# A change to a kernel

A Trainium2 kernel in Tile. Each change is traced through the code before it is run; then its result is given, and at the end why.

## The inputs

From the reference program:

~~~python
D_MODEL = 1024
BATCH = 1
SEQ = 1024
DEPTH = 1
A_HEADS = 8
A_HEAD_DIM = 64
A_QK = A_HEADS * 2 * A_HEAD_DIM
A_V = A_HEADS * 2 * A_HEAD_DIM
Q_BLOCK = 128
M_HEADS = 4
M_INNER = D_MODEL
M_HEAD_DIM = M_INNER // M_HEADS
CONV_WIDTH = 4
CHUNK = 64
NUM_BUCKETS = 32
MAX_DISTANCE = 128
D_FF = 4 * D_MODEL
N_IN = 2 * A_QK + A_V + 4 * M_INNER + 2 * M_HEADS + 2 * D_MODEL
EPS = 1e-6
kernel_name = "hybrid_diffattn_mlstm_gated_block"
_drawn_inputs = setup_inputs
def setup_inputs(seed: int = 0) -> dict:
    key = jax.random.key(seed)
    ks = jax.random.split(key, 24)
    nrm = lambda k, shape, sc: jax.random.normal(k, shape, jnp.float32) * sc
    gain = lambda k, shape: 1.0 + 0.02 * jax.random.normal(k, shape, jnp.float32)
    return {
        "x": nrm(ks[0], (BATCH, SEQ, D_MODEL), 1.0),
        "c": nrm(ks[1], (BATCH, D_MODEL), 1.0),
        "w_ada": nrm(ks[2], (DEPTH, D_MODEL, 6 * D_MODEL), 0.5 * D_MODEL ** -0.5),
        "b_ada": nrm(ks[3], (DEPTH, 6 * D_MODEL), 0.02),
        "norm_mix_g": gain(ks[4], (DEPTH, D_MODEL)),
        "norm_ffn_g": gain(ks[5], (DEPTH, D_MODEL)),
        "w_in": nrm(ks[6], (DEPTH, D_MODEL, N_IN), D_MODEL ** -0.5),
        "b_igate": nrm(ks[7], (DEPTH, M_HEADS), 0.1),
        "b_fgate": jnp.linspace(3.0, 6.0, M_HEADS, dtype=jnp.float32)[None, :] + nrm(ks[8], (DEPTH, M_HEADS), 0.1),
        "qn_g": gain(ks[9], (DEPTH, A_HEAD_DIM)),
        "kn_g": gain(ks[10], (DEPTH, A_HEAD_DIM)),
        "lam_qk": nrm(ks[11], (DEPTH, 4, A_HEAD_DIM), 0.1),
        "subln_g": gain(ks[12], (DEPTH, 2 * A_HEAD_DIM)),
        "rel_table": nrm(ks[13], (NUM_BUCKETS, A_HEADS), 0.5),
        "conv_w": nrm(ks[14], (DEPTH, CONV_WIDTH, 2 * M_INNER), CONV_WIDTH ** -0.5),
        "conv_b": nrm(ks[15], (DEPTH, 2 * M_INNER), 0.02),
        "mhn_g": gain(ks[16], (DEPTH, M_HEAD_DIM)),
        "w_a": nrm(ks[17], (DEPTH, A_V, D_MODEL), A_V ** -0.5),
        "w_m": nrm(ks[18], (DEPTH, M_INNER, D_MODEL), M_INNER ** -0.5),
        "w_out": nrm(ks[19], (DEPTH, D_MODEL, D_MODEL), D_MODEL ** -0.5),
        "w_ff1": nrm(ks[20], (DEPTH, D_MODEL, D_FF), D_MODEL ** -0.5),
        "w_ff2": nrm(ks[21], (DEPTH, D_FF, D_MODEL), D_FF ** -0.5),
    }
def setup_inputs(seed=0):
    import zlib
    import numpy as np
    out = dict(_drawn_inputs(seed))
    spreads = {}
    factors = {'norm_mix_g': 8.0,
     'norm_ffn_g': 6.206,
     'b_igate': 64.0,
     'qn_g': 8.0,
     'kn_g': 8.0,
     'lam_qk': 6.873,
     'subln_g': 32.024,
     'rel_table': 2.852,
     'conv_b': 64.0,
     'mhn_g': 34.288}
    for name, (base, spread) in spreads.items():
        noise = np.random.default_rng([zlib.crc32(name.encode()), seed]).standard_normal(out[name].shape)
        drawn = base * np.exp(spread * noise) if base else spread * noise
        out[name] = __import__('jax').numpy.asarray(drawn.astype(out[name].dtype))
    for name, factor in factors.items():
        out[name] = (out[name] * factor).astype(out[name].dtype)
    return out
~~~

## The kernel

This version passes the check below. Parts that the changes do not touch are left out, as marked.

~~~python
import math
from contextlib import ExitStack
import concourse.bass as bass
import concourse.tile as tile
from concourse import mybir
from concourse._compat import with_exitstack
F32 = mybir.dt.float32
F32R = mybir.dt.float32r
BF16 = mybir.dt.bfloat16
AF = mybir.ActivationFunctionType
ALU = mybir.AluOpType
AX = mybir.AxisListType
PSUM = bass.MemoryType.PSUM
DRAM = bass.MemoryType.DRAM
P = 128
S = 1024
D = 1024
NT = S // P
KT = D // P
AH = 8
MH = 4
DFF = 4096
# ... lines 23 to 37 left out
):
    nc = tc.nc
    x2 = x[0]
    out2 = out[0]
    cp = ctx.enter_context(tc.tile_pool(name="cp", bufs=1))
    dp = ctx.enter_context(tc.tile_pool(name="dp", bufs=1, space=DRAM))
    wp = ctx.enter_context(tc.tile_pool(name="wp", bufs=2))
    xp = ctx.enter_context(tc.tile_pool(name="xp", bufs=4))
    sp = ctx.enter_context(tc.tile_pool(name="sp", bufs=1))
    pp = ctx.enter_context(tc.tile_pool(name="pp", bufs=1, space=PSUM))
    BUFS = {"v": 4, "r": 8, "e": 4, "u": 2, "b": 2, "f": 5, "m": 4}
    def wt(tag, shape, name, dt=F32):
        return sp.tile(shape, dt, name=name, tag=tag, bufs=BUFS[tag])
    def bank(tag, name):
        return pp.tile([P, 512], F32, name=name, tag=tag, bufs={"mm": 2, "pa": 3, "pb": 3}[tag])
# ... lines 53 to 57 left out
    xn_d = dp.tile([S, D], F32, name="xn_d")
# ... lines 59 to 67 left out
    class Params:
        def __init__(self, name, n):
            self.n, self.r = n, 0
            self.rows = wt("u", [n, P], name + "r")
            self.cols = cp.tile([P, n], F32, name=name)
        def add(self, src, n):
            r = self.r
            pin(nc.sync.dma_start(self.rows[r:r + n, 0:src.shape[-1]], src))
            self.r += n
            return self.cols[:, r:r + n]
        def turn(self):
            tp = bank("pb", "tp")
# ... lines 80 to 90 left out
    shf = cp.tile([P, 2, KT], F32, name="shf")
    gsf = cp.tile([P, KT], F32, name="gsf")
# ... lines 93 to 97 left out
    at = cp.tile([P, 3, 2, MH], F32, name="at")
    dec = cp.tile([P, 2, MH], F32, name="dec")
    turn = [0]
    def split_lo(dst, src, hi, pool=None):
        if pool is None:
            turn[0] += 1
            pool = turn[0] % 2
        return (nc.gpsimd if pool else nc.vector).tensor_tensor(dst, src, hi.bitcast(F32), op=ALU.subtract)
    def load_w(parts, n, pool=None, factor=None):
        hi = wp.tile([P, 2048], F32R, name="w_hi", tag="wh")
        lo = wp.tile([P, 2048], F32R, name="w_lo", tag="wl")
        for q, (src, sel) in enumerate(parts):
            st = wp.tile([P, 1024], F32, name="w_st", tag="ws", bufs=2)
            m = src.shape[1]
            nc.sync.dma_start(st.rearrange("p (n c) -> p n c", n=m), src)
            sv = st.rearrange("p (n c) -> p n c", n=m)
            if factor is not None:
                nc.vector.tensor_tensor(sv, sv, factor(q), op=ALU.mult)
            hv, lv = (sel(t.rearrange("p (n c) -> p n c", n=n)) for t in (hi, lo))
            nc.scalar.activation(hv, sv, AF.Copy)
            split_lo(lv, sv, hv, pool)
        return tuple(t.rearrange("p (n c) -> p n c", n=n) for t in (hi, lo))
    def rows_of(n):
        return [(lambda v, q=q: v[:, q * n // 2:(q + 1) * n // 2, :]) for q in range(2)]
    def load_cols(w, c0, pool=None, factor=None):
        src = w[:, c0:c0 + 256].rearrange("(k p) c -> p k c", p=P)
        return load_w([(f(src), f) for f in rows_of(KT)], KT, pool, factor)
    def mm3(o, ah, al, bh, bl, first, last):
        nc.tensor.matmul(o, lhsT=ah, rhs=bh, start=first, stop=False)
        nc.tensor.matmul(o, lhsT=ah, rhs=bl, start=False, stop=False)
        nc.tensor.matmul(o, lhsT=al, rhs=bh, start=False, stop=last)
    class ActX:
        def __init__(self, name):
            self.t = [[xp.tile([P, 4, S], F32R, name=f"{name}{r}{i}", tag="x") for i in range(2)] for r in range(2)]
        def at(self, k, t0, n):
            return tuple(self.t[r][k // 4][:, k % 4, t0:t0 + n] for r in range(2))
    class ActY:
        def __init__(self, name):
            self.h = [wt("r", [P, S], f"{name}h{k}", F32R) for k in range(8)]
            self.l = [wt("v" if k < 4 else "e", [P, S], f"{name}l{k}", F32R) for k in range(8)]
        def at(self, k, t0, n):
            return self.h[k][:, t0:t0 + n], self.l[k][:, t0:t0 + n]
# ... lines 140 to 151 left out
    def proj_tok(a, w, o, j):
        for k in range(KT):
            ah, al = a.at(k, j * P, P)
            mm3(o, ah, al, w[0][:, k, :], w[1][:, k, :], k == 0, k == KT - 1)
    def proj_feat(a, w, o, c0, t0, n=512):
        for k in range(KT):
            bh, bl = a.at(k, t0, n)
            mm3(o, w[0][:, k, c0:c0 + P], w[1][:, k, c0:c0 + P], bh, bl, k == 0, k == KT - 1)
    def feat_steps(a, get_w, c0, t0, tag, out):
        box = []
        def step(q):
            if not q:
                box.append(bank(tag, "ps"))
            w = get_w()
            for k in range(q * KT // 2, (q + 1) * KT // 2):
                bh, bl = a.at(k, t0, 512)
                mm3(box[0], w[0][:, k, c0:c0 + P], w[1][:, k, c0:c0 + P], bh, bl, k == 0, k == KT - 1)
            if q == 2 - 1:
                out(box[0])
        return [lambda q=q: step(q) for q in range(2)]
    def tok_steps(a, get_w, j, tag, out):
        box = []
        def step(t, q):
            if not box:
                box.append(bank(tag, "ps"))
            w = get_w()
            for k in range(q * KT // 1, (q + 1) * KT // 1):
                ah, al = a.at(k, (j + t) * P, P)
                mm3(box[0][:, t * 256:(t + 1) * 256], ah, al, w[0][:, k, :], w[1][:, k, :], k == 0, k == KT - 1)
            if t and q == 1 - 1:
                out(box[0])
        return [lambda t=t, q=q: step(t, q) for t in range(2) for q in range(1)]
    def once(load):
        box = []
        def get():
            if not box:
                box.append(load())
            return box[0]
        return get
    def rsqrt(dst, src, n, scale):
        nc.vector.tensor_scalar(dst, src, scale, EPS, op0=ALU.mult, op1=ALU.add)
        nc.gpsimd.tensor_tensor(dst, dst, nhalf[:, 0:n], op=ALU.pow)
    def rsqrt_newton(dst, src, n, scale):
        nt = cp.tile([P, 2, 16], F32, name="nt", tag="nt", bufs=2)
        aa, tt = nt[:, 0, 0:n], nt[:, 1, 0:n]
        nc.vector.tensor_scalar(aa, src, scale, EPS, op0=ALU.mult, op1=ALU.add)
        nc.scalar.activation(dst, aa, AF.Ln)
        nc.scalar.activation(dst, dst, AF.Exp, scale=-0.5)
        nc.vector.tensor_tensor(tt, dst, dst, op=ALU.mult)
        nc.vector.scalar_tensor_tensor(tt, tt, -0.5, aa, op0=ALU.mult, op1=ALU.mult)
        nc.vector.scalar_tensor_tensor(dst, tt, 1.5, dst, op0=ALU.add, op1=ALU.mult)
    def run(steps):
        for f in steps:
            f()
    def weave(main, filler):
        done = 0
        for i, f in enumerate(main):
            f()
            want = (i + 1) * len(filler) // len(main)
            run(filler[done:want])
            done = want
# ... lines 213 to 222 left out
    xs, tps = {}, {}
    def x_square(j):
        xt = xs[j] = wt("v", [P, D], "xt")
        nc.sync.dma_start(xt, x2[j * P:(j + 1) * P, :])
        jk = wt("f", [P, D], "jk", BF16)
        pin(nc.scalar.activation(jk, xt, AF.Square, accum_out=ssx[:, j:j + 1]))
# ... lines 229 to 232 left out
    def x_turn(j):
        xt = xs.pop(j)
# ... lines 235 to 239 left out
        for q, tp in enumerate(tps.pop(j)):
# ... lines 241 to 243 left out
    def load_mod(q, j):
        wa = wt("e", [P, 2, 512], "wa")
        src = w_ada[0, j * P:(j + 1) * P, 0:2048].rearrange("p (s c) -> p s c", s=2)
# ... lines 247 to 261 left out
    def modulate(q):
# ... lines 263 to 275 left out
        def step(n):
            m, k = n // 2, n % 2 * 2
            v = xT[q][m][:, k:k + 2, :]
            for i in range(2):
                kk = q * 4 + k + i
                vi, g, b = v[:, i, :], gsc[:, kk:kk + 1], shg[:, 0, kk:kk + 1]
                if q:
                    pin(nc.vector.tensor_scalar(vi, vi, g, b, op0=ALU.mult, op1=ALU.add))
                else:
                    pin(nc.scalar.activation(vi, vi, AF.Identity, bias=b, scale=g))
            hh, hl = (hT.t[r][q][:, k:k + 2, m * 256:(m + 1) * 256] for r in range(2))
            pin(nc.scalar.activation(hh, v, AF.Copy))
            run(rest[-1:])
            rest.append(lambda: pin(split_lo(hl, v, hh, n % 2 > 0)))
            if n == 7:
                run(rest[-1:])
        return [lambda n=n: step(n) for n in range(8)]
    gb = cp.tile([P, 8], F32, name="gb")
    def first_unit(mos, wgs):
# ... lines 295 to 297 left out
        def half(q, js=range(NT)):
            ks = range(q * 4, q * 4 + 4)
            for j in js:
# ... lines 301 to 310 left out
                if j % 4 == 3:
                    for k in ks:
                        b = hT.at(k, (j // 4) * 512, 512)
                        nc.tensor.matmul(
                            gps[j // 4][0:16, :], lhsT=wgs[:, k, :], rhs=b[0], start=k == 0, stop=False,
                            skip_group_check=True,
                        )
                        nc.tensor.matmul(
                            gps[j // 4][0:8, :], lhsT=wgs[:, k, 0:8], rhs=b[1], start=False, stop=k == KT - 1,
                            skip_group_check=True,
# ... lines 321 to 327 left out
    def ml_gates(gps):
# ... lines 329 to 332 left out
        tp = bank("pa", "tp")
# ... lines 334 to 351 left out
        for q in range(2):
            tp = bank("pb", "tp")
# ... lines 354 to 369 left out
        tp = bank("pb", "tp")
# ... lines 371 to 382 left out
        cs, tot, end = ll[:, 0], ll[:, 1], ll[:, 2]
        nc.vector.tensor_tensor(cold, cold, cs, op=ALU.subtract)
# ... lines 385 to 397 left out
    def ada_unit(u):
        c0 = 2048 + u * 256
        box = []
        def gather():
            ac = cp.tile([P, 256], F32, name="ac", tag="ac", bufs=1)
            box.append(ac)
            src = w_ada[0][:, c0:c0 + 256].rearrange("(k p) c -> p k c", p=P)
            for q in range(2):
                st = wp.tile([P, 1024], F32, name="w_st", tag="ws", bufs=2)
# ... lines 407 to 416 left out
        def total():
            ac = box[0]
# ... lines 419 to 426 left out
            else:
# ... lines 428 to 431 left out
                s0 = (u - 4) * 2
# ... lines 433 to 437 left out
    def gate_unit(i):
        dst = (sga_d, sgm_d)[i // 4]
# ... lines 440 to 446 left out
            feat_steps(hT, get_w, t * P, t0, "mm", lambda ps, t=t, t0=t0: out(ps, t, t0))
            for t in range(2) for t0 in (0, 512)
        ), [])
    def ml_v(h, vts):
        w = []
        def step(jj):
            if not w:
                w.append(next_w())
            ps = bank("mm", "vps")
            for t in range(2):
                proj_tok(hT, w[0], ps[:, t * 256:(t + 1) * 256], jj * 2 + t)
            vt = wt("v", [P, 2, 2, 258], "vt", F32R)
            psv = ps.rearrange("p (t d) -> p t d", t=2)
            nc.scalar.activation(vt[:, :, 0, 0:256], psv, AF.Copy)
            nc.vector.tensor_tensor(vt[:, :, 1, 0:256], psv, vt[:, :, 0, 0:256].bitcast(F32), op=ALU.subtract)
            nc.gpsimd.memset(vt[:, :, 0, 256:258].bitcast(F32), 1.0)
            nc.gpsimd.memset(vt[:, :, 1, 256:258].bitcast(F32), 0.0)
            vts.append(vt)
# ... lines 465 to 467 left out
        return sum((tok_steps(hT, get_w, 2 * jj, "mm", lambda ps: mos.append(out_gate(ps))) for jj in range(4)), [])
    def ml_qk(h, qk, kcs):
        w = {}
        def step(i, t):
            scl = (0.5, 0.5 / 16.0)[i]
            if i not in w:
                w[i] = next_w()
            ch = i * 8 + h * 2 + t
            u = wt("u", [P, S + 3], "u")
            nc.gpsimd.memset(u[:, 0:3], 0.0)
            for t0 in (0, 512):
                ps = bank("mm", "ups")
                proj_feat(hT, w[i], ps, t * P, t0)
                nc.scalar.copy(u[:, 3 + t0:3 + t0 + 512], ps)
            ac = wt("b", [P, S], "cv")
            nc.vector.tensor_scalar(
                ac, u[:, 0:S], cvw[:, 0, ch:ch + 1], cvb[:, ch:ch + 1], op0=ALU.mult, op1=ALU.add
            )
            for j in range(1, 4):
                nc.vector.scalar_tensor_tensor(
                    ac, u[:, j:j + S], cvw[:, j, ch:ch + 1], ac, op0=ALU.mult, op1=ALU.add
                )
            sg = wt("e", [P, S], "sl")
            nc.scalar.activation(sg, ac, AF.Tanh, scale=0.5)
            nc.vector.scalar_tensor_tensor(ac, sg, 1.0, ac, op0=ALU.add, op1=ALU.mult)
            qh = wt("r", [P, S], "qk_h", F32R)
            ql = wt("r", [P, S], "qk_l", F32R)
            nc.scalar.activation(qh, ac, AF.Copy, scale=scl)
            nc.vector.scalar_tensor_tensor(ql, ac, scl, qh.bitcast(F32), op0=ALU.mult, op1=ALU.subtract)
            qk.append((qh, ql))
            if i == 1:
                kcs.append(ac)
        return [lambda i=i, t=t: step(i, t) for i in range(2) for t in range(2)]
    def ml_core(h, qk, kcs, vts, mos):
        state = {}
        def weights(g):
# ... lines 504 to 519 left out
            st = bank("pa", "st")
# ... lines 521 to 543 left out
        def keys(g):
            tp = bank("pb", "tp")
# ... lines 546 to 579 left out
        def inter(g):
            ch = state.pop(("ch", g))
            it = state["it", g] = wt("f", [P, 2, 258], "it")
            for tt in range(2):
                ts_ = slice(g * 256 + tt * P, g * 256 + (tt + 1) * P)
# ... lines 585 to 609 left out
        def finish(g):
# ... lines 611 to 615 left out
            tp = bank("pa", "tp")
# ... lines 617 to 627 left out
        def step(f, g):
            return lambda: f(g)
# ... lines 630 to 639 left out
        return steps, [step(finish, 3)]
    def at_start():
        tc.keep_in_program_order(nc.scalar.preload_act_table_set("natural_log_exp_and_others"))
        nc.vector.scalar_tensor_tensor(gsf, shf[:, 1, :], 1.0, gffn, op0=ALU.add, op1=ALU.mult)
# ... lines 644 to 647 left out
        lsum = cp.tile([P, 2], F32, name="lsum")
        nc.vector.tensor_reduce(lsum, lv[:, :, 0, :], axis=AX.X, op=ALU.add)
        nc.scalar.activation(lsum, lsum, AF.Exp)
        nc.vector.tensor_tensor(nlam, lsum[:, 1:2], lsum[:, 0:1], op=ALU.subtract)
        nc.vector.tensor_scalar(nlam, nlam, -LAM_INIT, None, op0=ALU.add)
        nc.vector.tensor_scalar(subg, subg, 1.0 - LAM_INIT, None, op0=ALU.mult)
        relt = cp.tile([32, AH], F32, name="relt")
        nc.sync.dma_start(relt, rel_table)
        hot = wt("b", [32, S], "hot")
        nc.sync.dma_start(hot, k_hot)
        ub = wt("b", [AH, S], "ub")
        for q in range(2):
            bp = bank("pb", "bp")
            nc.tensor.matmul(bp[0:AH, :], lhsT=relt, rhs=hot[:, q * 512:(q + 1) * 512], start=True, stop=True)
            nc.scalar.mul(ub[:, q * 512:(q + 1) * 512], bp[0:AH, :], 8.0)
# ... lines 663 to 665 left out
        nc.sync.dma_start(ub_d[:, P - 1:S + P - 1], ub)
    def at_qk(h, hd):
        get_w = once(next_w)
        hd["raw"] = {}
        def out(ps, hf, jj):
            if jj == 0:
                hd["raw"][hf] = wt("u", [P, 4, 256], "raw")
            nc.scalar.copy(hd["raw"][hf][:, jj * 2:jj * 2 + 2, :], ps.rearrange("p (t c) -> p t c", t=2))
        return sum((
            tok_steps(hT, get_w, hf * 4 + jj * 2, "mm", lambda ps, hf=hf, jj=jj: out(ps, hf, jj))
            for hf in range(2) for jj in range(2)
        ), [])
    def at_v(h, vts):
        w = []
        def step(jj):
            if not w:
                w.append(next_w())
            ps = bank("mm", "vps")
            for t in range(2):
                proj_tok(hT, w[0], ps[:, t * 256:(t + 1) * 256], jj * 2 + t)
            vt = wt("v", [P, 4, 2, P], "va", F32R)
            psv = ps.rearrange("p (a d) -> p a d", a=4)
            nc.scalar.activation(vt[:, :, 0, :], psv, AF.Copy)
            nc.vector.tensor_tensor(vt[:, :, 1, :], psv, vt[:, :, 0, :].bitcast(F32), op=ALU.subtract)
            vts.append(vt)
        return [lambda jj=jj: step(jj) for jj in range(4)]
    def at_prep(h, hd):
        hd["q"] = {}
        def norm(hf):
            if hf == 0:
                hd["k"] = [wt("r", [P, S], "kb", F32R) for _ in range(2)]
                bs = hd["bs"] = wt("b", [P, S], "bs")
                nc.sync.dma_start(
                    bs, bass.AP(tensor=ub_d.tensor, offset=ub_d.offset + h * (S + P), ap=[[1, P], [1, S]])
                )
            raw = hd["raw"][hf]
            sq = wt("e", [P, 4, 256], "sq")
            nc.scalar.activation(sq, raw, AF.Square)
            rr = cp.tile([P, 16], F32, name="rr", tag="rr", bufs=2)
            nc.vector.tensor_reduce(rr, sq.rearrange("p t (g d) -> p (t g) d", d=64), axis=AX.X, op=ALU.add)
            rsqrt_newton(rr, rr, 16, 1.0 / 64)
            rv = raw.rearrange("p t (g d) -> p (t g) d", d=64)
            nc.vector.tensor_tensor(rv, rv, rr.unsqueeze(2).to_broadcast([P, 16, 64]), op=ALU.mult)
        def turn_(hf, i):
            if i == 0:
                hd["q"][hf] = [wt("r", [P, 2, 512], "qe", F32R) for _ in range(2)]
            qe, kb = hd["q"][hf], hd["k"]
            ts_ = slice(hf * 512, hf * 512 + 512)
            tp = bank("pb", "tp")
            for t in range(4):
                nc.tensor.transpose(tp[:, t * P:(t + 1) * P], hd["raw"][hf][:, t, i * P:(i + 1) * P], ident)
            for e in range(2):
                pr = slice(e * 64, e * 64 + 64)
                po = slice(64 - e * 64, 128 - e * 64)
                if i == 0:
                    hi, lo = qe[e][pr, 0, :], qe[e][pr, 1, :]
                else:
                    hi, lo = kb[e][pr, ts_], kb[e][po, ts_]
                nc.scalar.activation(hi, tp[pr, :], AF.Copy, scale=qg[pr, i:i + 1])
                nc.vector.scalar_tensor_tensor(
                    lo, tp[pr, :], qg[pr, i:i + 1], hi.bitcast(F32), op0=ALU.mult, op1=ALU.subtract
# ... lines 727 to 733 left out
    def at_core(h, hd, vts):
        state = {}
        def soft(qi):
            hf, q4 = qi // 4, qi % 4
            n = (qi + 1) * P
            mneg = cp.tile([P, 4], F32, name="mneg", tag="mneg", bufs=3)
            ssum = cp.tile([P, 4], F32, name="ssum", tag="ssum", bufs=3)
            es = []
            for e in range(2):
                ee = wt("e", [P, S], "ee")
                step = 512 if n % 512 in (0, 256, 384) or n < 512 else n // 2
                for c0 in range(0, n, step):
                    w = min(step, n - c0)
                    lg = bank("pa", "lg")
                    for r in range(2):
                        nc.tensor.matmul(
                            lg[:, 0:max(256, w)], lhsT=hd["q"][hf][e][:, r, q4 * P:(q4 + 1) * P],
                            rhs=hd["k"][e][:, c0:c0 + max(256, w)], start=r == 0, stop=r == 1,
                        )
                    first = 3.0e38 if c0 == 0 else mneg[:, 2 + e:3 + e]
                    last = mneg[:, e:e + 1] if c0 + w >= n else mneg[:, 2 + e:3 + e]
                    nc.vector.tensor_tensor_reduce(
                        ee[:, c0:c0 + w], lg[:, 0:w], hd["bs"][:, n - c0 - w:n - c0][:, ::-1], -0.125, first,
                        ALU.add, ALU.min, last,
                    )
                nc.scalar.activation(
                    ee[:, 0:n], ee[:, 0:n], AF.Exp, bias=mneg[:, e:e + 1], scale=-1.0, accum_out=ssum[:, e:e + 1]
                )
                es.append(ee)
# ... lines 763 to 770 left out
        def turn_p(qi):
            pe = state[qi][0]
            state["pt", qi] = []
            for g in range((qi + 4) // 4):
                nb = min(4, qi + 1 - g * 4)
                tp = bank("pb", "tp")
                for b in range(nb):
                    kk = g * 4 + b
                    nc.tensor.transpose(tp[:, b * P:(b + 1) * P], pe[:, kk * P:(kk + 1) * P], ident)
                pth = wt("f", [P, 512], "pth", F32R)
                ptl = wt("f", [P, 512], "ptl", F32R)
                nc.scalar.activation(pth[:, 0:nb * P], tp[:, 0:nb * P], AF.Copy)
                nc.vector.tensor_tensor(
                    ptl[:, 0:nb * P], tp[:, 0:nb * P], pth[:, 0:nb * P].bitcast(F32), op=ALU.subtract
                )
                state["pt", qi].append((pth, ptl))
        def sums(qi):
            hf, q4 = qi // 4, qi % 4
            if q4 == 0:
                state["y", hf] = (wt("m", [P, 4, P], "yt"), cp.tile([P, 4], F32, name="ssy", tag="ssy", bufs=2))
            yt, ssy = state["y", hf]
            _, ssum = state.pop(qi)
            pts = state.pop(("pt", qi))
            pv = bank("pb", "pv")
# ... lines 795 to 801 left out
            nc.scalar.activation(yt[:, q4, :], pv[:, 128:256], AF.Copy, scale=ssum[:, 2:3])
# ... lines 803 to 805 left out
            nc.scalar.activation(pv[:, 256:384], yt[:, q4, :], AF.Square, accum_out=ssy[:, q4:q4 + 1])
            if q4 == 3:
                (rsqrt_newton if h < AH - 1 else rsqrt)(ssy, ssy, 4, 1.0 / P)
                nc.vector.tensor_tensor(yt, yt, ssy.unsqueeze(2).to_broadcast([P, 4, P]), op=ALU.mult)
        def finish(hf):
            yt, _ = state.pop(("y", hf))
            tp = bank("pb", "tp")
            for t in range(4):
                nc.tensor.transpose(tp[:, t * P:(t + 1) * P], yt[:, t, :], ident)
            yo = wt("m", [P, 512], "ya")
            nc.scalar.activation(yo, tp, AF.Copy, scale=subg)
            nc.gpsimd.dma_start(ya_d[h * P:(h + 1) * P, hf * 512:(hf + 1) * 512], yo)
        steps = []
        for n in range(8 + 1):
            if n < 8:
                steps.append(lambda qi=n: soft(qi))
            if 0 <= n - 1 < 8:
                steps.append(lambda qi=n - 1: turn_p(qi))
            if n >= 1:
                steps.append(lambda qi=n - 1: sums(qi))
            if n == 5:
                steps.append(lambda: finish(0))
        return steps, [lambda: finish(1)]
    def reload(a, src, pool=None):
        def step(t0, k):
            st = wp.tile([P, 2, 512], F32, name="w_st", tag="ws", bufs=2)
            nc.sync.dma_start(st, src[k * P:(k + 2) * P, t0:t0 + 512].rearrange("(k p) t -> p k t", p=P))
            for i in range(2):
                ah, al = a.at(k + i, t0, 512)
                nc.scalar.activation(ah, st[:, i, :], AF.Copy)
                split_lo(al, st[:, i, :], ah, pool)
        return [lambda t0=t0, k=k: step(t0, k) for t0 in (0, 512) for k in range(0, KT, 2)]
    def gated(src, f0, t0):
        sg = wt("f", [P, 512], "sg")
        nc.sync.dma_start(sg, src[f0:f0 + P, t0:t0 + 512])
# ... lines 841 to 845 left out
    def m_unit(ym, u):
        get_w = once(next_w)
        def part(t, t0):
            f0 = u * 256 + t * P
            box = []
            steps = feat_steps(
                ym, get_w, t * P, t0, "mm",
                lambda ps: nc.gpsimd.dma_start(mb_d[f0:f0 + P, t0:t0 + 512], box[0](ps)),
            )
            def start():
                box.append(gated(sgm_d, f0, t0))
                steps[0]()
            return [start] + steps[1:]
        return sum((part(t, t0) for t0 in (0, 512) for t in range(2)), [])
    def cols(c0, pool=None):
        plan.append(lambda: load_cols(w_in[0], c0, pool))
    def gate_cols(i):
        cols((C_GA, C_GM)[i // 4] + (i % 4) * 256, True)
    def qk_cols(h):
        srcs = [
            w_in[0][:, c0 + h * P:c0 + (h + 1) * P].rearrange("(k p) c -> p k c", p=P) for c0 in (C_AQ, C_AK)
        ]
        plan.append(lambda: load_w([(srcs[q], lambda v, q=q: v[:, :, q * P:(q + 1) * P]) for q in range(2)], KT, True))
    AT_GATES = {0: 3, 2: 4, 4: 5, 5: 6, 6: 7}
    cols(C_MO)
    for h in range(MH):
        for c0 in (C_MQ, C_MK, C_MV):
            cols(c0 + h * 256)
# ... lines 874 to 885 left out
    for u in range(4):
        plan.append(lambda u=u: load_cols(w_m[0], u * 256, True))
    ada = [ada_unit(u) for u in range(16)]
    qk, kcs, vts, mos = [], [], [], []
    for j in range(NT + 3):
        if j < NT:
            x_square(j)
        if 1 <= j <= NT:
            x_turn(j - 1)
        if j < NT:
            x_rms(j)
        if 2 <= j < NT + 2:
# ... lines 898 to 900 left out
        if j == 2:
            par = Params("par", 67)
            gmix = par.add(row(norm_mix_g), KT)
            bada = par.add(row(b_ada), 6 * KT).rearrange("p (s k) -> p s k", s=6)
            gffn = par.add(row(norm_ffn_g), KT)
# ... lines 906 to 909 left out
            wg = wt("f", [P, KT, 8], "wg")
            wgs = wt("f", [P, KT, 16], "wgs", F32R)
            pin(nc.sync.dma_start(wg, w_in[0][:, C_MG:C_MG + 8].rearrange("(k p) c -> p k c", p=P)))
            nc.scalar.activation(wgs[:, :, 0:8], wg, AF.Copy)
            nc.vector.tensor_tensor(wgs[:, :, 8:16], wg, wgs[:, :, 0:8].bitcast(F32), op=ALU.subtract)
            for i, g in enumerate((b_igate, b_fgate)):
# ... lines 916 to 919 left out
    weave(modulate(0), [lambda j=j: load_mod(1, j) for j in range(NT)])
    half, gps = first_unit(mos, wgs)
    half(0, range(5))
    later = modulate(1)
    half(0, range(5, NT))
    run(later)
    ahead()
    half(1)
# ... lines 928 to 932 left out
    qg = cp.tile([P, 2], F32, name="qg")
    for i, g in enumerate((qn_g, kn_g)):
        for hf in range(2):
            nc.sync.dma_start(qg[hf * 64:(hf + 1) * 64, i:i + 1], g.rearrange("o d -> d o"))
    late = []
    heads = [dict() for _ in range(AH)]
    for h in range(MH):
        a = ada[4 * h:4 * h + 4]
        qs, vs = ml_qk(h, qk, kcs), ml_v(h, vts)
        run(qs[0:3] + late + [a[0][0]] + qs[3:4] + vs + [a[0][1]])
# ... lines 943 to 949 left out
            o = at_qk(0, heads[0])
            n = len(o) // 2
            filler = [a[1][0]] + o[:n] + [a[1][1], a[2][0]] + o[n:] + [a[2][1], a[3][0], at_start]
        weave(core, filler)
        late = late + [a[3][1]]
    vts = []
    run(at_v(0, vts) + late + at_prep(0, heads[0]))
    late = []
    for h in range(AH):
        core, nlate = at_core(h, heads[h], vts)
        filler = list(late)
        if h + 1 < AH:
            filler += at_qk(h + 1, heads[h + 1])
            if h in AT_GATES:
                filler += gate_unit(AT_GATES[h])
            filler += at_prep(h + 1, heads[h + 1])
        else:
            ym = ActX("ym")
            units = sum((m_unit(ym, u) for u in range(4)), [])
            filler += reload(ym, ym_d, True) + units[0:12 * 2]
        weave(core, filler)
        late = nlate
        if h % 2 and h + 1 < AH:
            vts = []
            run(at_v(h + 1, vts))
    ya = ActY("ya")
    weave(late + units[12 * 2:], reload(ya, ya_d, False))
    mg = ActX("mg")
    for u in range(4):
        w = load_cols(w_a[0], u * 256, True)
        for t in range(2):
            f0 = u * 256 + t * P
            for t0 in (0, 512):
                mb = wt("m", [P, 512], "mb")
                nc.sync.dma_start(mb, mb_d[f0:f0 + P, t0:t0 + 512])
                gate = gated(sga_d, f0, t0)
                ps = bank("mm", "mps")
                proj_feat(ya, w, ps, t * P, t0)
                sg = gate(ps)
                nc.vector.tensor_tensor(sg, sg, mb, op=ALU.add)
# ... lines 990 to 1094 stand in the diff
]
_OUTS = [((1, S, D), "float32")]
def _constants():
    import numpy as np
    u = np.arange(P)
    sq = np.stack([
        np.eye(P), u[:, None] <= u[None, :], np.ones((P, P)),
    ]).astype(np.float32)
    dist = np.arange(S)
    nf = np.maximum(dist, 1).astype(np.float32)
    large = 16 + (np.log(nf / np.float32(16)) / np.float32(math.log(128 / 16)) * np.float32(16)).astype(np.int32)
    bucket = np.where(dist < 16, dist, np.minimum(large, 31))
    hot = (bucket[None, :] == np.arange(32)[:, None]).astype(np.float32)
    i = np.arange(32)[:, None] // 4
    t = np.arange(S)[None, :]
    rows = np.stack([t >= i * P, t != (i + 1) * P]).astype(np.float32)
    return {"k_sq": sq, "k_hot": hot, "k_rows": rows}
def kernel(**inputs):
    import numpy as _np
    import concourse.bacc as _bacc
    import concourse.tile as _tile
    from concourse import mybir as _mybir
    from concourse.bass_utils import run_bass_kernel_spmd as _run
    nc = _bacc.Bacc("TRN2", target_bir_lowering=False, num_devices=1)
    arrays, args = {}, []
    given = {n: _np.ascontiguousarray(inputs[n]) for n in _INS}
    for name, a in {**given, **_constants()}.items():
        arrays[f"in_{name}_dram"] = a
        args.append(nc.dram_tensor(f"in_{name}_dram", a.shape, _mybir.dt.from_np(a.dtype), kind="ExternalInput").ap())
    for i, (shape, dtype) in enumerate(_OUTS):
        dt = _mybir.dt.from_np(_np.dtype(dtype))
        args.append(nc.dram_tensor(f"out_{i}_dram", shape, dt, kind="ExternalOutput").ap())
    with _tile.TileContext(nc) as tc:
        kernel_body(tc, *args)
    r = _run(nc, [arrays], core_ids=[0])
    got = tuple(r.results[0][f"out_{i}_dram"] for i in range(len(_OUTS)))
    return got[0]
~~~

## The check

Each version is built for the chip and then run in the instruction-level simulator with its race detector on. The run must end, and the outputs must be finite and agree with the reference within bounds. A version can fail by a data race, a semaphore race, a deadlock, NaN or inf, wrong values, a read of memory that it has not written, or a refusal by the build. The simulator fills memory that was never written with NaN and refuses most reads of bytes that still belong to an earlier tile. Tile gives a tile its slot at its first write; tiles of one tag take their slots in the order in which the code first writes them, while other ready work may be reordered; a deadlock over slots is found when the kernel is built. The race detector takes semaphore waits and drains, with what follows from them, as order. Queue order serves between TensorE's matmuls and transposes, except in the row-tile case below; on another engine it does not order a compute instruction's write after an earlier compute instruction's read, whatever the distance. It also counts as data races, when nothing orders them, two engines on one PSUM bank and 32-partition quadrant, reads included; two matmuls from different row tiles of one tiling mode into one bank and quadrant; and two Pool instructions in which different Q7 cores both read or both write the same 16 partitions, the cores being counted from each operand's start partition. A wait on an engine's compute instruction covers its earlier compute instructions. Most reads of SBUF or PSUM bytes last written under another tensor's name are refused, padding included.

## Change 1, to the kernel above

~~~diff
--- before.py
+++ after.py
@@ -990,105 +990,361 @@
                 gh, gl = mg.at(u * 2 + t, t0, 512)
                 nc.scalar.activation(gh, sg, AF.Copy, scale=0.5)
                 nc.vector.scalar_tensor_tensor(gl, sg, 0.5, gh.bitcast(F32), op0=ALU.mult, op1=ALU.subtract)
-    hF = ActY("hF")
     gta = [wt("f", [P, 512], "gta") for _ in range(2)]
     for i in range(2):
         nc.sync.dma_start(gta[i], gt_d[0, :, i * 512:(i + 1) * 512])
-    def out_proj(hf, u):
+    ssq = cp.tile([P, NT, 4], F32, name="ssq")
+    ssf = cp.tile([P, NT], F32, name="ssf")
+    def x_rows(hf):
+        tags = ("v",) * 4 if hf else ("u", "u", "b", "b")
+        xr = [wt(tags[t], [P, D], "xr") for t in range(4)]
+        for t in range(4):
+            j = hf * 4 + t
+            nc.sync.dma_start(xr[t], x2[j * P:(j + 1) * P, :])
+        return xr
+    def out_w(u):
         g2 = gta[u // 2][:, (u % 2) * 256:(u % 2) * 256 + 256].unsqueeze(1).to_broadcast([P, 4, 256])
-        w = load_cols(w_out[0], u * 256, True, lambda q: g2)
+        return load_cols(w_out[0], u * 256, True, lambda q: g2)
+    def out_proj(hf, xr, w, u, n):
         cs = slice(u * 256, (u + 1) * 256)
-        for jj in range(2):
-            rows = slice((hf * 4 + jj * 2) * P, (hf * 4 + jj * 2 + 2) * P)
-            xs = wt("m", [P, 2, 256], "xs")
-            nc.sync.dma_start(xs, x2[rows, cs].rearrange("(t p) d -> p t d", p=P))
+        def step(jj):
             ps = bank("mm", "wps")
             for t in range(2):
                 proj_tok(mg, w, ps[:, t * 256:(t + 1) * 256], hf * 4 + jj * 2 + t)
-            nc.vector.tensor_tensor(xs, ps.rearrange("p (t c) -> p t c", t=2), xs, op=ALU.add)
-            nc.gpsimd.dma_start(xn_d[rows, cs].rearrange("(t p) d -> p t d", p=P), xs)
-    def norm2(hf):
-        xr = []
-        def rows(t):
-            j = hf * 4 + t
-            xt = wt("u" if t < 2 else "b", [P, D], "xf")
-            nc.sync.dma_start(xt, xn_d[j * P:(j + 1) * P, :])
-            jk = wt("f", [P, D], "jk", BF16)
-            ssf = cp.tile([P, 1], F32, name="ssf", tag="ssf", bufs=4)
-            nc.scalar.activation(jk, xt, AF.Square, accum_out=ssf)
-            rsqrt(ssf, ssf, 1, 1.0 / D)
-            nc.vector.tensor_scalar(xt, xt, ssf, None, op0=ALU.mult)
-            xr.append(xt)
+            for t in range(2):
+                xt = xr[jj * 2 + t]
+                j = hf * 4 + jj * 2 + t
+                nc.vector.tensor_tensor(xt[:, cs], ps[:, t * 256:(t + 1) * 256], xt[:, cs], op=ALU.add)
+                jk = wt("f", [P, 256], "jk", BF16)
+                nc.scalar.activation(jk, xt[:, cs], AF.Square, accum_out=ssq[:, j, u:u + 1])
+            if n == 3:
+                js = slice(hf * 4 + jj * 2, hf * 4 + jj * 2 + 2)
+                for t in range(2):
+                    nc.sync.dma_start(
+                        xn_d[(js.start + t) * P:(js.start + t + 1) * P, :], xr[jj * 2 + t]
+                    )
+                nc.vector.tensor_reduce(ssf[:, js], ssq[:, js, :], axis=AX.X, op=ALU.add)
+                rsqrt(ssf[:, js], ssf[:, js], 2, 1.0 / D)
+                for t in range(2):
+                    xt, r = xr[jj * 2 + t], ssf[:, js.start + t:js.start + t + 1]
+                    nc.vector.tensor_scalar(xt, xt, r, None, op0=ALU.mult)
+        return [lambda jj=jj: step(jj) for jj in range(2)]
+    def norm_feat(hf, xr, dst):
         def feat(k):
             tp = bank("pb", "tp")
             for t in range(4):
                 nc.tensor.transpose(tp[:, t * P:(t + 1) * P], xr[t][:, k * P:(k + 1) * P], ident)
-            hv = wt("f", [P, 512], "hv")
-            nc.vector.tensor_scalar(hv, tp, gsf[:, k:k + 1], shf[:, 0, k:k + 1], op0=ALU.mult, op1=ALU.add)
-            fh, fl = hF.at(k, hf * 512, 512)
-            nc.scalar.activation(fh, hv, AF.Copy)
-            split_lo(fl, hv, fh)
-        return [lambda t=t: rows(t) for t in range(4)], [lambda k=k: feat(k) for k in range(KT)]
-    for u in range(4):
-        out_proj(0, u)
-    rows0, feat0 = norm2(0)
-    run(rows0)
-    for u in range(2):
-        out_proj(1, u)
-    run(feat0[0:4])
-    out_proj(1, 2)
-    run(feat0[4:8])
-    out_proj(1, 3)
-    rows1, feat1 = norm2(1)
-    run(rows1)
+            nc.vector.tensor_scalar(dst(k), tp, gsf[:, k:k + 1], shf[:, 0, k:k + 1], op0=ALU.mult, op1=ALU.add)
+        return [lambda k=k: feat(k) for k in range(KT)]
+    def parts(dst, src, pool):
+        nc.scalar.activation(dst[0], src, AF.Copy)
+        split_lo(dst[1], src, dst[0], pool)
+    def sub(o, a, b, pool):
+        (nc.gpsimd if pool else nc.vector).tensor_tensor(o, a, b, op=ALU.subtract)
+    def add(o, a, b, pool):
+        (nc.gpsimd if pool else nc.vector).tensor_tensor(o, a, b, op=ALU.add)
     NG = DFF // 256
-    gtf = wt("b", [P, D], "gtf")
+    act_d = dp.tile([DFF, S], F32, name="act_d")
+    xr0 = x_rows(0)
+    ws = {}
+    for n in range(4):
+        ws[n] = out_w(n)
+        run(out_proj(0, xr0, ws[n], n, n))
+    eb = [wt("e", [P, 2, 512], f"eb{k}") for k in range(4)]
+    rb = [[wt("r", [P, 2, 512], f"rb{r}{k}", F32R) for r in range(2)] for k in range(4)]
+    e_at = lambda k: eb[k // 2][:, k % 2, :]
+    r_at = lambda k: (rb[k // 2][0][:, k % 2, :], rb[k // 2][1][:, k % 2, :])
+    feat0 = norm_feat(0, xr0, e_at)
+    def half0(k):
+        feat0[k]()
+        parts(r_at(k), e_at(k), k % 2)
+    xr1 = x_rows(1)
+    f0 = [lambda k=k: half0(k) for k in range(KT)]
+    o = []
+    for n in range(4):
+        u = 3 - n
+        def load(u=u):
+            if u < 2:
+                ws[u] = out_w(u)
+        o.append(load)
+        o += [lambda n=n, u=u, i=i: out_proj(1, xr1, ws[u], u, n)[i]() for i in range(2)]
+    run(o[0:4])
+    for i in range(8):
+        f0[i]()
+        if i % 2:
+            run(o[3 + i:5 + i])
+    wturn = [0]
+    def w_tile():
+        wturn[0] += 1
+        t = wp.tile([P, 2048], F32R, name="w_op", tag="wh" if wturn[0] % 2 else "wl")
+        return t.rearrange("p (s r k c) -> p s r k c", s=2, r=2, k=4)
+    def mm_block(ps, a, b, first):
+        for k in range(4):
+            (ah, al), (bh, bl) = a(k), b(k)
+            for r, (p, q) in enumerate(((ah, bh), (ah, bl), (al, bh))):
+                nc.tensor.matmul(
+                    ps, lhsT=p, rhs=q, start=first and k == 0 and r == 0, stop=k == 3 and r == 2,
+                    skip_group_check=True,
+                )
+    def lhs(t, s):
+        return lambda k: (t[:, s, 0, k, :], t[:, s, 1, k, :])
+    B = {}
+    B[1] = r_at
+    B[2] = lambda k: r_at(4 + k)
+    class Group:
+        def __init__(self, g):
+            self.g = g
+        def store(self, t, t0, c):
+            r0 = self.g * 256 + t * P
+            nc.sync.dma_start(act_d[r0:r0 + P, t0:t0 + 512], c)
+        def square(self, dst, c):
+            nc.vector.scalar_tensor_tensor(dst, c, 0.0, c, op0=ALU.max, op1=ALU.mult)
+        def prod(self, i, ps, first):
+            mm_block(ps, self.a[i], B[i], first)
+        def load(self, early=False):
+            g = self.g
+            self.a = {}
+            if early:
+                st = wp.tile([P, 1024], F32, name="w_st", tag="ws", bufs=2)
+                st = st.rearrange("p (k c) -> p k c", k=KT)
+                nc.sync.dma_start(st, w_ff1[0][:, g * 256:g * 256 + P].rearrange("(k p) c -> p k c", p=P))
+                t = w_tile()
+                for s in range(2):
+                    parts((t[:, s, 0], t[:, s, 1]), st[:, s * 4:s * 4 + 4, :], True)
+                    self.a[1 + s] = lhs(t, s)
+                return
+            self.st = []
+            for q in range(2):
+                if g % 2:
+                    st = wt("u", [P, 1024], "w_st")
+                else:
+                    st = wp.tile([P, 1024], F32, name="w_st", tag="ws", bufs=2)
+                st = st.rearrange("p (k c) -> p k c", k=4)
+                nc.sync.dma_start(
+                    st, w_ff1[0][q * 512:(q + 1) * 512, g * 256:(g + 1) * 256].rearrange("(k p) c -> p k c", p=P)
+                )
+                self.st.append(st)
+        def weights(self, order):
+            (a11, a21), (a12, a22) = ((st[:, :, 0:P], st[:, :, P:2 * P]) for st in self.st)
+            out = []
+            for n, i in enumerate(order):
+                if n % 2 == 0:
+                    t = w_tile()
+                s = n % 2
+                if i == 7:
+                    s3 = wt("f", [P, 4, P], "s3")
+                    sub(s3, a11, a21, True)
+                    src = s3
+                elif i == 5:
+                    add(a21, a21, a22, True)
+                    src = a21
+                elif i == 6:
+                    sub(a11, a21, a11, True)
+                    src = a11
+                elif i == 3:
+                    sub(a12, a12, a11, True)
+                    src = a12
+                else:
+                    src = {1: a11, 2: a12, 4: a22}[i]
+                parts((t[:, s, 0], t[:, s, 1]), src, LOPS[i])
+                self.a[i] = lhs(t, s)
+        def first(self):
+            pa = bank("mm", "pa1")
+            self.m1 = wt("m", [P, 512], "m1")
+            self.prod(1, pa, True)
+            nc.scalar.activation(self.m1, pa, AF.Copy)
+            self.pa = pa
+        def second(self):
+            self.prod(2, self.pa, False)
+            c = wt("f", [P, 512], "c11")
+            nc.scalar.activation(c, self.pa, AF.Relu)
+            nc.vector.tensor_tensor(c, self.pa, c, op=ALU.mult)
+            self.store(0, 0, c)
+        def p7(self):
+            self.pc = bank("pb", "pc")
+            self.m7 = wt("b", [P, 512], "m7")
+            self.prod(7, self.pc, True)
+            nc.scalar.activation(self.m7, self.pc, AF.Copy)
+        def p5(self):
+            self.pb = bank("pa", "pb5")
+            self.prod(5, self.pb, True)
+            add(self.m7, self.pb, self.m7, False)
+        def p6(self):
+            pd = bank("mm", "pd")
+            self.prod(6, pd, True)
+            add(self.m1, pd, self.m1, False)
+            add(self.m7, self.m7, self.m1, False)
+            self.square(self.m7, self.m7)
+            self.store(1, 512, self.m7)
+        def p3(self):
+            self.prod(3, self.pb, False)
+            c = wt("f", [P, 512], "c12")
+            add(c, self.pb, self.m1, False)
+            self.square(c, c)
+            self.store(0, 512, c)
+        def p4(self):
+            self.prod(4, self.pc, False)
+            add(self.m1, self.pc, self.m1, False)
+            self.square(self.m1, self.m1)
+            self.store(1, 0, self.m1)
+    LOPS = {1: True, 2: True, 3: True, 4: True, 5: True, 6: True, 7: True}
+    PRE = 4
+    groups = [Group(g) for g in range(NG)]
+    for g in groups[0:2]:
+        g.load(True)
+    raw = xp.tile([P, 2, 4, 512], F32, name="raw", tag="x")
+    b_at = lambda k: raw[:, k // 4, k % 4, :]
+    feat1 = norm_feat(1, xr1, b_at)
+    for g in groups[0:2]:
+        g.first()
+    for g in groups[2:PRE]:
+        g.load(True)
+    for g in groups[0:2]:
+        g.second()
+    run(feat1[0:2])
+    for g in groups[2:PRE]:
+        g.first()
+    run(feat1[2:5])
+    for g in groups[2:PRE]:
+        g.second()
+    run(feat1[5:8])
+    T = {}
+    for i in (7, 5, 6, 4):
+        t = xp.tile([P, 2, 4, 512], F32R, name=f"t{i}", tag="x")
+        T[i] = t
+        B[i] = lambda k, t=t: (t[:, 0, k, :], t[:, 1, k, :])
+        if i == 6:
+            vb = [wt("v", [P, 2, 512], "vb", F32R) for _ in range(4)]
+            B[3] = lambda k: (vb[k][:, 0, :], vb[k][:, 1, :])
+        for k in range(4):
+            b11, b21, b12, b22 = e_at(k), e_at(4 + k), b_at(k), b_at(4 + k)
+            if i == 7:
+                src = wt("f", [P, 512], "t3")
+                sub(src, b22, b12, False)
+            elif i == 5:
+                src = b12
+                sub(b12, b12, b11, False)
+            elif i == 6:
+                parts(B[3](k), b22, True)
+                src = b22
+                sub(b22, b22, b12, False)
+            else:
+                src = b21
+                sub(b21, b21, b22, False)
+            parts(B[i](k), src, k % 2)
+    for n, g in enumerate(groups):
+        g_early = n < PRE
+        a_keep = g.a if g_early else None
+        g.load()
+        if g_early:
+            g.a = a_keep
+            g.weights((7, 5, 6, 3, 4))
+            for f in (g.p7, g.p5, g.p6, g.p3, g.p4):
+                f()
+        else:
+            g.weights((1, 7, 2, 5, 6, 3, 4))
+            for f in (g.first, g.p7, g.second, g.p5, g.p6, g.p3, g.p4):
+                f()
+    NC = DFF // 1024
+    order = (1, 7, 2, 4, 5, 6, 3)
+    acc = []
+    for n in range(3):
+        acc.append(xp.tile([P, 2, 4, 512], F32, name=f"acc{n}", tag="x"))
+    au, aa, av, ab, ac = (acc[n // 2][:, n % 2] for n in range(5))
+    for q, t0, c0 in ((aa, 0, 0), (ab, 0, 512), (ac, 512, 0), (av, 512, 512)):
+        nc.sync.dma_start(q, xn_d[t0:t0 + 512, c0:c0 + 512].rearrange("(t p) c -> p t c", p=P))
+    xs2 = xp.tile([P, 4, 2, 512], F32R, name="s_op", tag="x")
+    sets = {}
+    ub = [wt(t, [P, 2, 512], "s_op", F32R) for t in ("u", "u", "b", "b")]
+    sets["s", 0] = lambda k: (ub[k][:, 0, :], ub[k][:, 1, :])
+    sets["s", 1] = lambda k: (xs2[:, k, 0, :], xs2[:, k, 1, :])
+    for n in range(2):
+        tt = [wp.tile([P, 2048], F32R, name="t_op", tag=t).rearrange("p (k r c) -> p k r c", k=2, r=2) for t in ("wh", "wl")]
+        sets["t", n] = lambda k, tt=tt: (tt[k // 2][:, k % 2, 0, :], tt[k // 2][:, k % 2, 1, :])
+    cnt = [0]
+    def pool():
+        cnt[0] += 1
+        return cnt[0] % 2 > 0
+    st = {}
+    def fetch(c):
+        for half in range(2):
+            for k in range(4):
+                r0 = c * 1024 + half * 512 + k * P
+                w = wt("v" if half else "e", [P, D], "w2")
+                nc.sync.dma_start(w, w_ff2[0][r0:r0 + P, :])
+                (nc.gpsimd if pool() else nc.vector).tensor_tensor(w, w, gtf, op=ALU.mult)
+                a = wt("r", [P, S], "act")
+                nc.sync.dma_start(a, act_d[r0:r0 + P, :])
+                st[c, half, k] = (a, w)
+    def prep(c, n):
+        i = order[n % 7]
+        s, t = sets["s", n % 2], sets["t", n % 2]
+        for k in range(4):
+            (a1, w1), (a2, w2) = st[c, 0, k], st[c, 1, k]
+            a11, a21, a12, a22 = a1[:, 0:512], a1[:, 512:1024], a2[:, 0:512], a2[:, 512:1024]
+            b11, b12, b21, b22 = w1[:, 0:512], w1[:, 512:1024], w2[:, 0:512], w2[:, 512:1024]
+            if i == 1:
+                l, r = a11, b11
+            elif i == 7:
+                l, r = wt("m", [P, 512], "s3"), wt("f", [P, 512], "t3")
+                sub(l, a11, a21, pool())
+                sub(r, b22, b12, pool())
+            elif i == 2:
+                l, r = a12, b21
+            elif i == 4:
+                l, r = a22, b21
+                sub(b12, b12, b11, pool())
+                sub(b11, b22, b12, pool())
+                sub(b21, b21, b11, pool())
+            elif i == 5:
+                l, r = a21, b12
+                add(a21, a21, a22, pool())
+            elif i == 6:
+                l, r = a11, b11
+                sub(a11, a21, a11, pool())
+            else:
+                l, r = a12, b22
+                sub(a12, a12, a11, pool())
+            parts(s(k), l, pool())
+            parts(t(k), r, pool())
+    banks = {}
+    def product(c, n):
+        i = order[n % 7]
+        s, t = sets["s", n % 2], sets["t", n % 2]
+        if i in (1, 5):
+            banks["p"] = [bank(b, "p2") for b in ("mm", "mm", "pa", "pa")]
+        elif i in (7, 6):
+            banks["q"] = [bank(b, "q2") for b in ("pb", "pb", "pb", "pa")]
+        bs = banks["p" if i in (1, 2, 5, 3) else "q"]
+        d = {1: au, 7: av, 2: aa, 4: ac, 5: av, 6: au, 3: ab}[i]
+        last = c == NC - 1
+        for j in range(4):
+            ps = bs[j]
+            mm_block(ps, lambda k, j=j: tuple(v[:, j * P:(j + 1) * P] for v in s(k)), t, i in (1, 5, 7, 6))
+            if i == 1 and c == 0:
+                nc.scalar.activation(au[:, j], ps, AF.Copy)
+            elif i != 6 or not last:
+                add(d[:, j], ps, d[:, j], False)
+            if last and i in (4, 5):
+                for q in {4: (ac,), 5: (av, ab)}[i]:
+                    add(q[:, j], q[:, j], au[:, j], True)
+            if last and i == 6:
+                for q in (ac, av, ab):
+                    add(q[:, j], ps, q[:, j], False)
+            if last:
+                for q, t0, c0 in {2: ((aa, 0, 0),), 6: ((ac, 4, 0), (av, 4, 512)), 3: ((ab, 0, 512),)}.get(i, ()):
+                    nc.sync.dma_start(out2[(t0 + j) * P:(t0 + j + 1) * P, c0:c0 + 512], q[:, j])
+    gtf = wp.tile([P, 1024], F32, name="gtf", tag="ws", bufs=2)
     nc.sync.dma_start(gtf, gt_d[1])
-    acc = []
-    for j in range(NT):
-        if j % 4 == 0:
-            acc4 = xp.tile([P, 4, D], F32, name=f"acc{j}", tag="x")
-        acc.append(acc4[:, j % 4, :])
-        nc.sync.dma_start(acc[j], xn_d[j * P:(j + 1) * P, :])
-    def ff1(g):
-        w = load_cols(w_ff1[0], g * 256, True)
-        a4 = xp.tile([P, 4, S], F32R, name="act", tag="x")
-        a = [[a4[:, 2 * t + i, :] for i in range(2)] for t in range(2)]
-        def step(t, t0):
-            ts_ = slice(t0, t0 + 512)
-            ps = bank("mm", "fps")
-            proj_feat(hF, w, ps, t * P, t0)
-            sq = wt("f", [P, 512], "sqr")
-            nc.scalar.activation(sq, ps, AF.Relu)
-            nc.vector.tensor_tensor(sq, ps, sq, op=ALU.mult)
-            ah, al = a[t][0][:, ts_], a[t][1][:, ts_]
-            nc.scalar.activation(ah, sq, AF.Copy)
-            split_lo(al, sq, ah, True)
-        return a, [lambda t=t, t0=t0: step(t, t0) for t0 in (0, 512) for t in range(2)]
-    def ff2(g, a):
-        src = w_ff2[0][g * 256:(g + 1) * 256, :].rearrange("(k p) c -> p k c", p=P)
-        w = load_w([(f(src), f) for f in rows_of(2)], 2, True, lambda q: gtf.unsqueeze(1))
-        for j in range(NT):
-            js = slice(j * P, (j + 1) * P)
-            for c0 in (0, 512):
-                cs = slice(c0, c0 + 512)
-                ps = bank("pa" if c0 else "pb", "o2")
-                for k in range(2):
-                    mm3(ps, a[k][0][:, js], a[k][1][:, js], w[0][:, k, cs], w[1][:, k, cs], k == 0, k == 1)
-                nc.vector.tensor_tensor(acc[j][:, cs], ps, acc[j][:, cs], op=ALU.add)
-                if g == NG - 1:
-                    nc.sync.dma_start(out2[js, cs], acc[j][:, cs])
-    a0, s0 = ff1(0)
-    a1, s1 = ff1(1)
-    weave(s0[0:2] + s1[0:2], feat1)
-    run(s0[2:4] + s1[2:4])
-    pend = [a0, a1]
-    for g in range(2, NG + 2):
-        ff2(g - 2, pend.pop(0))
-        if g < NG:
-            a, st = ff1(g)
-            run(st)
-            pend.append(a)
+    fetch(0)
+    prep(0, 0)
+    for n in range(7 * NC):
+        c = n // 7
+        if n + 1 < 7 * NC:
+            prep((n + 1) // 7, n + 1)
+        if n % 7 == 5 and c + 1 < NC:
+            fetch(c + 1)
+        product(c, n)
 _INS = [
     "x", "c", "w_ada", "b_ada", "norm_mix_g", "norm_ffn_g", "w_in", "b_igate", "b_fgate", "qn_g", "kn_g",
     "lam_qk", "subln_g", "rel_table", "conv_w", "conv_b", "mhn_g", "w_a", "w_m", "w_out", "w_ff1", "w_ff2",
~~~

### Trace

1. Hunks, in the diff's order.
 - `hF = ActY` is dropped. `ssq`, `ssf` are added in `cp`; `x_rows` takes tags u,u,b,b or v×4.
 - `out_proj` adds into resident rows, squares them, stores to `xn_d` and normalises.
 - `norm_feat` writes through `dst(k)`. `act_d` is a new DRAM tile.
 - `eb` (e×4), `rb` (r×8), `raw`, `T[7,5,6,4]` (x) and `vb` (v×4) hold the right operand.
 - `Group` does ff1 by seven block products with mm, pa and pb banks.
 - `acc0..2` and `xs2` (x), `ub` (u,u,b,b), `tt` (wh, wl) and `fetch`/`prep`/`product` do ff2 by seven products.

2. Residual rows. For hf=0, u=n=0..3. For hf=1, `u = 3 - n`, so u=3,2 reuse `ws[3]`, `ws[2]` and u=1,0 reload. Tags wh and wl have 2 slots each, and the last two loads are exactly `ws[2]`, `ws[3]`. `load(1)` comes after both steps of n=0 and of n=1. List `o` has 12 entries: `run(o[0:4])`, then i=1,3,5,7 run `o[4:6]`, `o[6:8]`, `o[8:10]`, `o[10:12]`. All run. `n == 3` is the last column block in both halves, so all four `ssq[:, j, u]` columns are written before the reduce.

3. Does `xn_d` receive normalised rows? The DMA from `xr` is written before `tensor_scalar(xt, xt, r...)`, so the scaling is a write after the DMA's read, an access pair that Tile tracks and orders. Unnormalised rows land, as the residual needs. `ssf[:, js]` is [P,2], and `rsqrt` uses `nhalf[:, 0:2]`, narrower than the 4 it already serves. The engine chain vector, Pool, vector runs through tracked tiles.

4. Tag f: at most two `gta` are held until the last `out_w(0)`, which leaves at least three for `jk`. Later users (`c11`, `s3`, `t3`) come after. Tag m: four early groups each hold `m1`, four slots; group 4's `m1` is written after group 0's `p4` read its own. No cycle.

5. Tag x has 4 slots. `raw` needs one of `mg`'s, and `mg` is last read in `o[11]`, before `feat1` writes `raw`. Then T7, T5, T6 fill the pool and T4 is a fifth tile. Is that a deadlock? T4's first write is `parts(B[4](0), b21)`. `raw` must be released first, and its remaining readers are `sub(b21, b21, b22, False)` for k=1..3. Those touch `eb` and `raw` only and need nothing from T4, so they are ready work that may pass the blocked activation. After k=3 `raw` is free. `B[3]` was copied to `vb` at i==6, so no later group reads `raw`. It closes.

6. ff1 algebra. The views give A11,A21 from K half 0 and A12,A22 from half 1. `weights`: 7 is A11-A21; 5 makes a21=S1=A21+A22; 6 makes a11=S2=S1-A11; 3 makes a12=A12-S2; 4 is A22. In the order (1,7,2,5,6,3,4) the raw a11 and a12 are read before being overwritten. Right side: T3=B22-B12, T1=B12-B11, `B[3]`=B22 before overwriting, T2=B22-T1, T4=B21-T2. `B[2]` keeps the original B21 in `rb`.

7. ff1 sums. `second`: P1+P2=C11. After `p6`: m1=P1+P6=U, m7=P7+P5+U=C22, stored (1,512). `p3`: P5+P3+U=C12, stored (0,512). `p4`: P7+P4+U=C21 with this sign of T4, stored (1,0). `square` is max(c,0)·c. Correct.

8. ff1 banks. `first` takes mm and holds it to `second`; `p7` holds pb to `p4`; `p5` holds pa to `p3`; `p6` takes the other mm. Early, groups 0,1 take both mm banks and finish `second` before groups 2,3 start. Each accumulation owns its bank, since live tiles never share one. The second block uses start=False after a `stop`; the Trainium skill's PSUM page says last_mm has no observable effect and that a matmul without first_mm adds where its bits are set. Reads in between leave the bits alone. Vector adds have one PSUM input each.

9. Weight slots. `w_tile` alternates wh and wl; seven weights make 4 tiles, two per tag, and five make 3. The previous group's products are written before the next group's weights, so releases do not depend on later ones. Even groups stage in ws, odd in u; `xr0`'s u rows are last read in `feat0`. Early loads fill a[1] and a[2] from columns g*256..+128 for all eight k, and `a_keep` preserves the dict only as a base; products 1 and 2 are already done.

10. ff2 operands. `fetch(c)` uses e4, v4, r8. `eb` ends at step 5; `vb` and `rb` end with group 15. `act_d` rows c*1024..+1023 are those stored by groups 4c..4c+3, under the same DRAM tile. At n=5 the order is `prep(c,6)`, `fetch(c+1)`, `product(5)`, so all reads of chunk c's tiles are already written. n=6 preps n=7 with c=1. At n=27 no prep is made.

11. ff2 transforms in order 1,7,2,4,5,6,3. At 4: b12=T1, b11=B22-T1=T2, b21=B21-T2. At 5: S1,T1. At 6: S2,T2. At 3: A12-S2,B22. Every raw operand is consumed before its overwrite. Set parity: `prep(n+1)` writes the set that `product(n-1)` used, a tracked write after read.

12. ff2 banks. p takes mm,mm,pa,pa and q takes pb,pb,pb,pa, eight in all. Product 5 rewrites p after product 2's reads; product 6 rewrites q after 4's. Never more than 3 pa are needed.

13. ff2 sums. au: P1, plus P6 except in the last chunk; `au` is first written by the c=0 Copy before any add. aa: P1+P2. av: P7 then P5. ac: P7+P4. ab: P5+P3. In the last chunk ac at 4 and av,ab at 5 add au, already holding the last P1, and all three add the last P6 from PSUM at 6. `ab` adds its last P5+P3 at 3, then is stored. Each quadrant is stored after its final addition: aa at 2, ac,av at 6, ab at 3; rows (t0+j)*128 match the `(t p)` loading. Pool adds there read SBUF only.

14. x slots in ff2: acc0, acc1, acc2, xs2, four in all; T7..T4 end with group 15. `gtf` takes one ws slot with no later ws user. `cp` grows by about 160 bytes and loses four `ssf`; shapes in the other tags do not exceed earlier ones. Could a new name catch an old closure? `parts`, `pool`, `order`, `st`, `ub` are parameters or locals where used earlier in the printed lines. The left-out lines cannot be checked for this.

15. Precision: the transforms are fp32 and each product keeps hi·hi, hi·lo and lo·hi, so cancellation costs a few bits. The check's bounds are not printed; a small risk remains.

16. No fault was found. The riskiest access is T4's first write against the full x tag; `sub(b21, b21, b22, False)`, independent of T4, lets `raw` go. Second is the numeric margin. The forecast is that it passes.

Verdict before the run: it passes the check (chance of passing: 84 in 100).

### Result

The version passed the check.

## Why change 1 passed

A near version deadlocked:

~~~text
DeadlockException: Deadlock detected!
Tile w_st_15608 (needed by I-15609, InstDMACopy from kernel.py::1123) is waiting for a slot of tag 'u' of pool 'sp' (bufs=2); all of that tag's slots are held by w_st_15410, w_st_15412.
Tile w2_17365 (needed by I-17366, InstDMACopy from kernel.py::1274) is waiting for a slot of tag 'v' of pool 'sp' (bufs=4); all of that tag's slots are held by vb_15274, vb_15275, vb_15276, vb_15277.
Tile m7_15334 (needed by I-15347, InstActivation from kernel.py::1167) is waiting for a slot of tag 'm' of pool 'sp' (bufs=4); all of that tag's slots are held by m1_15058, m1_15073, m1_15146, m1_15161.
[cut]
~~~

From that version to this one:

~~~diff
--- before.py
+++ after.py
@@ -1073,5 +1073,5 @@
         f0[i]()
         if i % 2:
-            run(o[4 + i:6 + i])
+            run(o[3 + i:5 + i])
     wturn = [0]
     def w_tile():
@@ -1163,5 +1163,5 @@
         def p7(self):
             self.pc = bank("pb", "pc")
-            self.m7 = wt("m", [P, 512], "m7")
+            self.m7 = wt("b", [P, 512], "m7")
             self.prod(7, self.pc, True)
             nc.scalar.activation(self.m7, self.pc, AF.Copy)
~~~

The tightest place is `m7` in `p7`. The four early groups (`PRE = 4`) each write `m1`, and the loop over `groups` starts only after that. Tag "m" has 4 slots (`"m": 4`), so `m1` of groups 0 to 3 fills it. Group 0's `m1` is read again in `p6` by `add(self.m7, self.m7, self.m1, False)`, then in `p3` and `p4`. It therefore cannot be released before `m7` exists.

With `m7` in tag "m", group 0's `p7` waits for a slot, but the `m1` of group 0 is freed only after later users of that same `m7`, and those of groups 1 to 3 only after users of their own `m7`, which are first written later in the same tag. The near version's message says this directly: `m7_15334` waits on tag 'm', held by `m1_15058`, `m1_15073`, `m1_15146`, `m1_15161`. The waits of `w_st_15608` on 'u' and `w2_17365` on 'v' are likely consequences, since the work that would free those slots stands behind the stopped groups.

`self.m7 = wt("b", [P, 512], "m7")` removes the cycle. The other line that differs, `run(o[4 + i:6 + i])`, is a separate fault: after `run(o[0:4])` it never runs `o[4]`, so one residual step and its `ssq` columns would be missing. It takes no part in the wait that the message reports for `m7`. Tag "b" has 2 slots. Its earlier holders, two rows of `xr0`, are last read by `feat0`, which is written before the groups. Each `m7` ends with the store in `p6`. `ub` takes "b" only after the last group.

The rule is that a tile gets its slot at first write and keeps it until its last access. The first half is in the check's text, and the message agrees with the second: the `m1` tiles, which are still to be read, hold every slot.

The trace in hindsight. The forecast was right. Step 4 comes nearest to the deciding point: it counts four `m1` in four slots and the wait of group 4's `m1` on group 0's `p4`. It then writes "No cycle" without asking which tag `m7` uses, and no later step asks, so the pass rests there on an unasked question.

Step 5's close look at T4 and `raw` is sound, and the build confirms that this slot wait resolves. The result also settles step 15's doubt about precision within this check, and step 14's doubt about names in left-out lines. Those two steps rested on bounds or lines not printed. Behaviour on a chip: not run.

To carry over. When a restructured kernel keeps one tile per group alive across several groups, count the slots of its tag at the next first write in that tag, and, if they are all held, check that at least one holder's last access does not depend on the tile being requested, nor on a tile of that tag that is first written after it.
